# A change to a kernel

A Trainium2 kernel in Tile. Each change is traced through the code before it is run; then its result is given, and at the end why.

## The inputs

From the reference program:

~~~python
D_MODEL = 2048
BATCH = 1
SEQ = 256
DEPTH = 2
CTX_LEN = 256
GRID_W = 64
N_MOD = 6
NORM_EPS = 1e-6
NEG_INF = -1e30
ATTN_HEAD_DIM = 128
ATTN_Q_HEADS = (D_MODEL // 2) // ATTN_HEAD_DIM
ATTN_KV_HEADS = max(1, ATTN_Q_HEADS // 4)
ATTN_GROUP = ATTN_Q_HEADS // ATTN_KV_HEADS
WINDOW = 128
ATTN_BLOCK = 128
ROPE_THETA = 10000.0
GDN_HEAD_DIM = 128
GDN_HEADS = (D_MODEL // 2) // GDN_HEAD_DIM
GDN_CONV = 5
DELTA_CHUNK = 64
N_DIR = 2
FOURIER_GROUPS = 8
FOURIER_GROUP_DIM = D_MODEL // FOURIER_GROUPS
FFN_HIDDEN = -(-(8 * D_MODEL) // (3 * 256)) * 256
ATTN_W = ATTN_Q_HEADS * ATTN_HEAD_DIM
KV_W = ATTN_KV_HEADS * ATTN_HEAD_DIM
GDN_W = GDN_HEADS * GDN_HEAD_DIM
IN_SPLITS = (ATTN_W, KV_W, KV_W, 3 * GDN_W, GDN_W, N_DIR * GDN_HEADS, N_DIR * GDN_HEADS)
IN_WIDTH = sum(IN_SPLITS)
IN_OFFSETS = tuple(int(o) for o in np.cumsum(IN_SPLITS)[:-1])
MIX_WIDTH = ATTN_W + GDN_W
kernel_name = 'hybrid_swa_gdn_fourier_dit_trunk'
~~~

The reference program's inputs, by name, type and shape:

~~~text
x: float32 [1, 256, 2048]
c: float32 [1, 2048]
ctx: float32 [1, 256, 2048]
c_ctx: float32 [2048]
w_ada: float32 [2, 2048, 12288]
b_ada: float32 [2, 12288]
g_pre_mix: float32 [2, 2048]
g_post_mix: float32 [2, 2048]
g_pre_ffn: float32 [2, 2048]
g_post_ffn: float32 [2, 2048]
w_in: float32 [1, 2048, 5664]
w_conv: float32 [1, 5, 3072]
attn_sink: float32 [1, 8]
gdn_a_log: float32 [1, 2, 8]
gdn_dt_bias: float32 [1, 2, 8]
gdn_norm: float32 [1, 128]
w_out_mix: float32 [1, 2048, 2048]
w_fourier: float32 [1, 2048, 2048]
w_gate: float32 [2, 2048, 5632]
w_up: float32 [2, 2048, 5632]
w_down: float32 [2, 5632, 2048]
~~~

## The kernel

This version passes the check below. Parts that the changes do not touch are left out, as marked.

~~~python
import math
from contextlib import ExitStack
import numpy as np
import concourse.bass as bass
import concourse.tile as tile
from concourse import mybir
from concourse._compat import with_exitstack
F32 = mybir.dt.float32
F32R = mybir.dt.float32r
BF16 = mybir.dt.bfloat16
AF = mybir.ActivationFunctionType
ALU = mybir.AluOpType
AX = mybir.AxisListType
P = 128
D = 2048
KC = D // P
SEQ = 256
HID = 5632
NJ = HID // 512
JA = 6
EPS = 1e-6
HD = 128
NEG = -1.0e30
SQ = HD ** -0.5
AHEAD = 1
YS = 1.0
YF = 18
ORATE = 5.0
F0RATE = 3.9
FRATE = 0
F1RATE = 10.0
LD1 = 3
LD2 = 4
LD3 = 3.5
LD4 = 4.5
YSUB = 1.5
MAN = []
MAN2 = []
GATE = 0
PSPLIT = 0
NACT = 2
MSHARE = 1.0
MRATE = 4
WHO = "ddppdd" + "dgdgpd" * 4 + "dg"
PRE = 4
SK_EV = 2
SK_M = 2
SK_P = 3
def ada_split():
    return [(m, k) for k in range(KC) for m in range(2)], WHO
@with_exitstack
def trunk(ctx: ExitStack, tc: tile.TileContext, a: dict, dbg=None, stop=None):
    nc = tc.nc
    if dbg is None:
        dbg = lambda name, ap: None
    sb = ctx.enter_context(tc.tile_pool(name="sb", bufs=1))
    ps = ctx.enter_context(tc.tile_pool(name="ps", bufs=1, space=bass.MemoryType.PSUM))
    dr = ctx.enter_context(tc.tile_pool(name="dr", bufs=2, space=bass.MemoryType.DRAM))
    uid = [0]
    def T(shape, tag, bufs, dt=F32):
        uid[0] += 1
        return sb.tile(list(shape), dt, tag=tag, bufs=bufs, name=f"{tag}_{uid[0]}")
    def C(shape, name, dt=F32):
        return sb.tile(list(shape), dt, tag=name, bufs=1, name=name)
    def big(shape, dt=F32):
        return T(shape, "S16", 4, dt)
    def t4(shape, dt=F32):
        return T(shape, "T4", 2, dt)
    def kch(shape, dt=F32):
        return T(shape, "KCH", 2, dt)
    def ktok(shape, dt=F32):
        return T(shape, "KTOK", 1, dt)
    def vtok(shape, dt=F32):
        return T(shape, "VTOK", 1, dt)
    def zt(shape, dt=F32):
        return T(shape, "ZT", 4, dt)
    def at(shape, dt=F32):
        return T(shape, "A", 2, dt)
    def qch(shape, dt=F32):
        return T(shape, "QCH", 2, dt)
    def e2(shape, dt=F32):
        return T(shape, "E2", 3, dt)
    def c2(shape, dt=F32):
        return T(shape, "C2", 3, dt)
    def acc():
        uid[0] += 1
        return ps.tile([P, 512], F32, tag="acc", bufs=4, name=f"acc_{uid[0]}")
    def sm():
        uid[0] += 1
        return ps.tile([P, 512], F32, tag="sm", bufs=4, name=f"sm_{uid[0]}")
    clock = [0.0]
    def mm(out, l, r, start, stop):
        clock[0] += max(64, int(np.prod(r.shape[1:]))) * (4 if r.dtype == F32 else 1) / 2400.0
        nc.tensor.matmul(out, l, r, start=start, stop=stop)
    def col(n):
        return T([P, 8], "col", 10)[:, 0:n]
    V = nc.vector
    S = nc.scalar
    def split(hi, lo, src):
        S.activation(hi, src, AF.Copy)
        V.tensor_sub(lo, src, hi.bitcast(F32))
    pace = [0.0, 0.0]
    latest = []
    nload = [0]
    def every(us):
        pace[:] = [us, clock[0] + us]
    pool_share = [0, 0]
    ahead = []
    seq = []
    def load_w(src, n=1024):
        if not seq and not ahead:
            return load_w1(src, n)
        while seq and len(ahead) < 1 + AHEAD:
            ahead.append(load_w1(seq.pop(0)))
        return ahead.pop(0)
    def load_w1(src, n=1024):
        nload[0] += 1
        raw = T([P, 1024], "araw", 2) if not pace[0] and nload[0] % 5 > 2 else T([P, 1024], "raw", 3)
        nc.sync.dma_start(raw[:, :n], src)
        out = []
        for c in range(0, n, 512):
            w = min(512, n - c)
            hi = T([P, 512], "whi", 4, F32R)
            lo = T([P, 512], "wlo", 4, F32R)
            S.activation(hi[:, :w], raw[:, c:c + w], AF.Copy)
            pool_share[1] += pool_share[0]
            eng = V
            if pool_share[1] >= 1.0:
                pool_share[1] -= 1.0
                eng = nc.gpsimd
            eng.tensor_sub(lo[:, :w], raw[:, c:c + w], hi[:, :w].bitcast(F32))
# ... lines 132 to 134 left out
    ident = C([P, P], "ident")
# ... lines 136 to 162 left out
    gains = C([P, 4, 2, KC], "gains")
# ... lines 164 to 168 left out
    dy = dr.tile([2, 2, 8, 4, 32, 32], F32, tag="dy", name="dy", bufs=1)
# ... lines 170 to 176 left out
    nc.gpsimd.dma_start(gnorm, a["gnorm"])
    def bcast_cols(dst, cols):
        n = len(cols)
        for q in range(0, n, 4):
            p = sm()
            m = min(4, n - q)
            for i in range(m):
                mm(p[:, i * P:(i + 1) * P], cols[q + i].to_broadcast([P, P]), ident, True, True)
            S.activation(dst(q, m), p[:, 0:m * P], AF.Copy)
# ... lines 186 to 190 left out
    bcast_cols(lambda q, m: ccb[q // 8][:, (q % 8) * P:(q % 8 + m) * P],
               [c2c[:, k, 1:2] for k in range(KC)])
    def ada_dot(w, rows, dst, junk):
        V.scalar_tensor_tensor(out=junk, in0=w, scalar=1.0, in1=rows, op0=ALU.mult,
                               op1=ALU.mult, accum_out=dst)
# ... lines 196 to 215 left out
    def bg(n):
        for _ in range(n):
            if ada_n[0] < 320:
                next(ada_it)
                ada_n[0] += 1
    def ada_until(mods):
        bg(max(0, 32 * mods - ada_n[0]))
    def rstd(ssq, n, dim):
        r = col(n)
        v = col(n)
        V.tensor_scalar(v, ssq, 1.0 / dim, EPS, ALU.mult, ALU.add)
        S.activation(r, v, AF.Sqrt)
        V.reciprocal(r, r)
        q = col(n)
        V.tensor_tensor(out=q, in0=r, in1=r, op=ALU.mult)
        V.tensor_tensor(out=q, in0=q, in1=v, op=ALU.mult)
        V.tensor_scalar(q, q, -0.5, 1.5, ALU.mult, ALU.add)
        V.tensor_tensor(out=r, in0=r, in1=q, op=ALU.mult)
        return r
# ... lines 235 to 240 left out
    def sraw():
        tag, n = (("araw", 2), ("OG", 2), ("ZT", 4))[nraw[0] % 3]
        nraw[0] += 1
        return T([P, 1024], tag, n)
# ... lines 245 to 283 left out
        src = (xt, ct)[i // 2][:, i % 2]
        nc.sync.dma_start(src, (a["x"], a["ctx"])[i // 2][i % 2])
        S.activation(kch([P, D], BF16), src, AF.Square, accum_out=ssq[:, i:i + 1])
    r0 = rstd(ssq, 4, D)
    dg = c2([P, 2, 2, P])
# ... lines 289 to 293 left out
        for i, src in enumerate((ct, xt)):
# ... lines 295 to 298 left out
    hT = [[big([P, KC, SEQ], F32R) for _ in range(2)] for _ in range(2)]
    def mod_h(scale, shift, src, hi, lo, eng=V):
        S.activation(hi, src, AF.Identity, scale=scale, bias=shift)
        tmp = T([P, 256], "K1", 3)
        eng.tensor_scalar(tmp, src, scale, shift, ALU.mult, ALU.add)
        eng.tensor_sub(lo, tmp, hi.bitcast(F32))
    def mm3(out, w, wsl, s, k, first, last, off):
        wh, wl = w
        o = out[:, off:off + 256]
        mm(o, wh[:, wsl], hT[s][0][:, k, :], first, False)
        mm(o, wl[:, wsl], hT[s][0][:, k, :], False, False)
        mm(o, wh[:, wsl], hT[s][1][:, k, :], False, last)
    def mm3w(out, w, wsl, k, first, last):
        mm3(out, w, wsl, 1, k, first, False, 0)
        mm3(out, w, wsl, 0, k, False, last, 256)
# ... lines 314 to 316 left out
    def mod_k(k):
        V.tensor_tensor(out=mk[:, k], in0=aacc[:, k, :, :, 0], in1=aacc[:, k, :, :, 1], op=ALU.add)
        V.tensor_tensor(out=mk[:, k], in0=mk[:, k], in1=bada[:, 0, 0:2, k:k + 1].to_broadcast([P, 2, 2]), op=ALU.add)
        V.tensor_scalar(sc1[:, k], mk[:, k, 1], 1.0, gains[:, 0, 0, k:k + 1], ALU.add, ALU.mult)
        for s in range(2):
            mod_h(sc1[:, k, s:s + 1], mk[:, k, 0, s:s + 1], xnT[k // 2][:, k % 2, (1 - s) * 256:(2 - s) * 256],
                  hT[s][0][:, k], hT[s][1][:, k], nc.gpsimd)
    wk = {}
    def proj_k(k):
        w = wk.pop(k)
        for b in range(4):
            mm3w(p0[b], w[0], slice(b * P, (b + 1) * P), k, k == 0, k == KC - 1)
        mm3(p0q, w[1], slice(0, P), 0, k, k == 0, False, 0)
        mm3(p0q, w[1], slice(P, 2 * P), 0, k, False, k == KC - 1, 256)
        mm3w(pab[0:32], w[1], slice(2 * P, 2 * P + 32), k, k == 0, k == KC - 1)
# ... lines 332 to 354 left out
        V.tensor_tensor(out=l, in0=x, in1=l, op=ALU.subtract)
        V.tensor_scalar(l, l, -1e-3, 1e-3, ALU.max, ALU.min)
        V.scalar_tensor_tensor(out=y, in0=l, scalar=1.0, in1=y, op0=ALU.add, op1=ALU.mult)
# ... lines 358 to 365 left out
    V.tensor_tensor(out=zz[:, 0], in0=pv[:, :, 0:16],
                    in1=smallr[:, 0:1, :].to_broadcast([P, 4, 16]), op=ALU.add)
# ... lines 368 to 370 left out
    V.tensor_tensor(out=za, in0=za, in1=zz, op=ALU.min)
    za = exp_fine(za, [P, 2, 4, 16])
    S.activation(za, za, AF.Ln, bias=1.0)
    V.scalar_tensor_tensor(out=zz, in0=zz, scalar=0.0, in1=za, op0=ALU.max, op1=ALU.add)
    ea = exp_fine(smallr[:, 1, :], [P, 16])
    gg = C([P, 4, 8, 2], "gg")
    V.scalar_tensor_tensor(out=gg.rearrange("p c h d -> p c (h d)"), in0=zz[:, 0], scalar=-1.0,
                           in1=ea.unsqueeze(1).to_broadcast([P, 4, 16]), op0=ALU.mult, op1=ALU.mult)
# ... lines 379 to 386 left out
    for d in range(2):
        gd = T([P, 32], "gd", 2)
        V.tensor_copy(gd.rearrange("p (c h) -> p c h", c=4), gg[:, :, :, d])
        mm(pgc[:, d * 32:(d + 1) * 32], tri[:, d, :], gd, True, True)
        mm(pgc[:, 64 + d * 32:96 + d * 32], ones, gd, True, True)
        V.tensor_copy(gc[:, :, :, d], pgc[:, d * 32:(d + 1) * 32].rearrange("p (c h) -> p c h", c=4))
        V.tensor_copy(gl[:, :, :, d], pgc[:, 64 + d * 32:96 + d * 32].rearrange("p (c h) -> p c h", c=4))
    V.scalar_tensor_tensor(out=lbmg.rearrange("p c h d -> p c (h d)"), in0=zz[:, 1], scalar=-1.0,
                           in1=gc.rearrange("p c h d -> p c (h d)"), op0=ALU.mult, op1=ALU.subtract)
    S.activation(egc, gc, AF.Exp)
    S.activation(egl, gl, AF.Exp)
    def conv_silu(p, blk, dst, n):
        ca = c2([P, n, 256])
        pv = p[:, 0:n * 256].rearrange("p (s t) -> p s t", s=n)
        S.activation(ca, pv, AF.Copy, scale=wconv[:, blk, 2:3])
        for j in (0, 1, 3, 4):
            o = j - 2
            lo, hi = max(0, -o), min(256, 256 - o)
            V.scalar_tensor_tensor(out=ca[:, :, lo:hi], in0=pv[:, :, lo + o:hi + o],
                                   scalar=wconv[:, blk, j:j + 1], in1=ca[:, :, lo:hi],
                                   op0=ALU.mult, op1=ALU.add)
        S.activation(dst, ca.rearrange("p s t -> p (s t)"), AF.Silu)
    ogdn = [None, None]
    heads = {}
    lens = C([P, 4, 2, 6], "lens")
    fins_left = {g: 6 for g in range(4)}
    dK = dr.tile([4, P, 2, 512], F32, tag="dK", name="dK", bufs=1)
    dKt = dr.tile([4, P, 2, 512], F32, tag="dKt", name="dKt", bufs=1)
    dVt = dr.tile([4, P, 2, 512], F32, tag="dVt", name="dVt", bufs=1)
    dQ = dr.tile([4, P, 2, 256], F32, tag="dQ", name="dQ", bufs=1)
    def turn(src, dst):
        p = sm()
        for c in range(4):
            nc.tensor.transpose(p[:, c * P:(c + 1) * P], src[:, c * P:(c + 1) * P], ident)
        S.activation(dst, p, AF.Copy)
        return dst
    def fin_k(g, hh, p, H=None):
        kc = e2([P, 512]) if H is None else H["K"][:, hh]
        conv_silu(p, 8 + 2 * g + hh, kc, 2)
        if H is None:
            S.dma_start(dK[g][:, hh], kc)
        yield YF
        kt = turn(kc, e2([P, 512]) if H is None else H["Kt"][:, hh].rearrange("p c f -> p (c f)"))
        if H is None:
            S.dma_start(dKt[g][:, hh], kt)
        sq = c2([P, 4, HD])
        kv_ = kt.rearrange("p (c f) -> p c f", c=4)
        V.tensor_tensor(out=sq, in0=kv_, in1=kv_, op=ALU.mult)
        V.tensor_reduce(out=lens[:, g, hh, 0:4], in_=sq, op=ALU.add, axis=AX.X)
        fins_left[g] -= 1
    def fin_v(g, hh, p, H=None):
        vc = e2([P, 512]) if H is None else H["V"][:, hh]
        conv_silu(p, 16 + 2 * g + hh, vc, 2)
        yield YF
        if H is None:
            S.dma_start(dVt[g][:, hh], turn(vc, e2([P, 512])))
        else:
            turn(vc, H["Vt"][:, hh].rearrange("p c f -> p (c f)"))
        fins_left[g] -= 1
    def fin_q(g, hh, p, H=None):
        qc = c2([P, 256]) if H is None else H["Q"][:, hh]
        conv_silu(p, 2 * g + hh, qc, 1)
        if H is None:
            S.dma_start(dQ[g][:, hh], qc)
        yield YF
        sq = T([P, 256], "K1", 3)
        V.tensor_tensor(out=sq, in0=qc, in1=qc, op=ALU.mult)
        yield 3
        pq = sm()
        for c in range(2):
            mm(pq[:, c:c + 1], sq[:, c * P:(c + 1) * P], ones[:, 0:1], True, True)
        V.tensor_copy(lens[:, g, hh, 4:6], pq[:, 0:2])
        fins_left[g] -= 1
    todo = []
    done = set()
    def add(gen, name=None):
        todo.append([gen, clock[0], name])
    def step():
        while pace[0] and pace[1] <= clock[0]:
            pace[1] += pace[0]
            bg(1)
        for t in list(todo):
            if t[1] <= clock[0]:
                d = next(t[0], None)
                if d is None:
                    todo.remove(t)
                    done.add(t[2])
                else:
                    t[1] = clock[0] + d * YS
    def drain(name=None):
        while todo and (name is None or name not in done):
            clock[0] = max(clock[0], min(t[1] for t in todo))
            step()
    def gdn_proj(g):
        for fin, base, n in ((fin_k, 8, 2), (fin_v, 16, 2), (fin_q, 0, 1)):
            for hh in range(2):
                p = acc()
                for hf in range(2):
                    w = load_w(a["w_gdn"][base + 2 * g + hh, hf])
                    for kk in range(8):
                        k = hf * 8 + kk
                        sl = slice(kk % 4 * P, (kk % 4 + 1) * P)
                        if n == 2:
                            mm3w(p, w[kk // 4], sl, k, k == 0, k == KC - 1)
                        else:
                            mm3(p, w[kk // 4], sl, 0, k, k == 0, k == KC - 1, 0)
                        step()
                add(fin(g, hh, p))
        add(gdn_a(g), f"a{g}")
        add(gdn_b(g), f"b{g}")
    def bl(i, n=32):
        return slice(n * i, n * i + n)
    def gdn_a(g):
        while fins_left[g] or (g > 0 and f"a{g - 1}" not in done) or (g > 1 and f"b{g - 2}" not in done):
            yield 1
        if g == 0:
            K, Q = H["K"], H["Q"]
        else:
            K, Q = kch([P, 2, 512]), qch([P, 2, 256])
            S.dma_start(K, dK[g])
            S.dma_start(Q, dQ[g])
        hs = slice(2 * g, 2 * g + 2)
        gs = T([P, 128], "gsc", 2)
        off = [0]
        def sc_(*shape):
            n = int(np.prod(shape))
            v = gs[:, off[0]:off[0] + n]
            off[0] += n
            if len(shape) == 2:
                return v.rearrange("p (c h) -> p c h", c=shape[0])
            return v.rearrange("p (c h d) -> p c h d", c=shape[0], h=shape[1])
# ... lines 518 to 523 left out
        S.activation(rk, lk, AF.Exp, scale=-0.5)
        S.activation(nk, lk[:, 2:4], AF.Exp, scale=0.5)
        S.activation(rq, lq, AF.Exp, scale=-0.5)
# ... lines 527 to 533 left out
        V.tensor_tensor(out=so2, in0=nk, in1=rq, op=ALU.mult)
# ... lines 535 to 538 left out
        V.tensor_tensor(out=dvs, in0=B, in1=gl[:, :, hs, :], op=ALU.add)
        S.activation(dvs, dvs, AF.Exp)
        prow = sm()
        for c in range(4):
            nc.tensor.transpose(prow[0:4, c * P:(c + 1) * P], R[:, c].rearrange("p h d -> p (h d)"), ident)
        split(rowhl[0:4], rowhl[32:36], prow[0:4, :])
        yield 3
        Z = [zt([P, 4, 2, P]) for _ in range(2)]
        Zv = [Z[d].rearrange("p c h f -> p (c h) f") for d in range(2)]
        A = at([P, 2, 2, 2, P])
        for hh in range(2):
            pg = sm()
            for c in range(4):
                cs = slice(c * P, (c + 1) * P)
                mm(pg[:, cs], K[:, hh, cs], K[:, hh, cs], True, True)
            pk = sm()
            for c in range(2):
                mm(pk[:, c * P:(c + 1) * P], K[:, hh, 256 + c * P:256 + (c + 1) * P],
                   Q[:, hh, c * P:(c + 1) * P], True, True)
            for d in range(2):
                q = hh * 2 + d
                pe = sm()
                mm(pe, selr[:, q, :], rowhl, True, False)
                for c in range(4):
                    mm(pe[:, c * P:(c + 1) * P], identb, maskd[d], False, c == 3)
                E = e2([P, 4, P])
# ... lines 565 to 576 left out
        dz = dr.tile([2, 8, 4, 32, 32], F32, tag="dz", name=f"dz{g}")
        S.dma_start(dz.rearrange("d e b r c -> (b r) (d e) c"), Zc.rearrange("p d e c -> p (d e) c"))
        YZ = t4([P, 4, 16, 16])
# ... lines 580 to 587 left out
        V.tensor_tensor(out=Zc.rearrange("p d e c -> p (d e) c"), in0=Zc.rearrange("p d e c -> p (d e) c"),
                        in1=off16.unsqueeze(1).to_broadcast([P, 16, 32]), op=ALU.mult)
        yield LD2
        Y = Y2[:, 0]
# ... lines 592 to 606 left out
    def gdn_b(g):
        while f"a{g}" not in done or (g > 0 and f"b{g - 1}" not in done):
            yield 1
        H = heads[g]
# ... lines 611 to 613 left out
        YD = t4([P, 2, 2, 8, 32])
# ... lines 615 to 704 left out
        St = T([P, 4, HD], "St", 1)
        for t in range(4):
# ... lines 707 to 759 left out
            yield 2
    def proj(warr, npair, lhs, tiles):
        out = {t: acc() for t in tiles}
        for kp in range(npair):
            for kk, (wh, wl) in enumerate(load_w(warr[kp])):
                k = 2 * kp + kk
                for t in tiles:
                    h, l = lhs(k, t)
                    mm(out[t], h, wh, k == 0, False)
                    mm(out[t], h, wl, False, False)
                    mm(out[t], l, wh, False, k == 2 * npair - 1)
                    step()
        return out
    def lhs_x(k, t):
        return tuple(hT[0][i][:, k, t * P:(t + 1) * P] for i in range(2))
    def lhs_kv(k, t):
        s, u = (1, t) if t < 2 else (0, t - 2)
        return tuple(hT[s][i][:, k, u * P:(u + 1) * P] for i in range(2))
    rope = C([P, 2, 3, 64], "rope")
    nc.gpsimd.dma_start(rope, a["k_rope"])
    def do_rope(dst, src, nh, t):
        sv = src.rearrange("p (h f) -> p h f", f=64)
        dv_ = dst.rearrange("p (h f) -> p h f", f=64)
        tmp = e2([P, nh * 2, 64])
        V.tensor_tensor(out=dv_, in0=sv, in1=rope[:, t, 0:1, :].to_broadcast([P, nh * 2, 64]), op=ALU.mult)
        V.tensor_tensor(out=tmp[:, 0::2], in0=sv[:, 1::2], in1=rope[:, t, 1:2, :].to_broadcast([P, nh, 64]), op=ALU.mult)
        V.tensor_tensor(out=tmp[:, 1::2], in0=sv[:, 0::2], in1=rope[:, t, 2:3, :].to_broadcast([P, nh, 64]), op=ALU.mult)
        V.tensor_tensor(out=dv_, in0=dv_, in1=tmp, op=ALU.add)
    dq = dr.tile([2, P, 4, 256], F32, tag="dq", name="dq", bufs=1)
    dk = dr.tile([P, 2, 4, P], F32, tag="dk", name="dk", bufs=1)
    dvv = dr.tile([P, 4, 256], F32, tag="dv", name="dvv", bufs=1)
    dzs = dr.tile([2, 2, P, 512], F32, tag="dzs", name="dzs", bufs=1)
# ... lines 792 to 807 left out
    def fin_qr(kv, pq_):
        for t in range(2):
            qr = c2([P, 512])
            do_rope(qr, pq_[t], 4, t)
            yield 4
            p = sm()
            for h in range(4):
                nc.tensor.transpose(p[:, h * P:(h + 1) * P], qr[:, h * P:(h + 1) * P], ident)
            qs = c2([P, 4, P])
            S.activation(qs.rearrange("p h f -> p (h f)"), p, AF.Copy)
            nc.gpsimd.dma_start(dq[kv][:, :, t * P:(t + 1) * P], qs)
    def fin_z(hf, pz):
        for t in range(2):
            zs = c2([P, 512])
            S.activation(zs, pz[t], AF.Silu)
            nc.gpsimd.dma_start(dzs[hf, t], zs)
        yield 1
    att = {}
    def attend(kv):
        for hp in range(2):
# ... lines 828 to 836 left out
            for i in range(2):
                h = kv * 4 + hp * 2 + i
                for t in range(2):
# ... lines 840 to 855 left out
                    for c in range(4):
                        nc.tensor.transpose(p[:, c * P:(c + 1) * P], pr[:, c * P:(c + 1) * P], ident)
                    PT = e2([P, 4, P])
                    S.activation(PT.rearrange("p c f -> p (c f)"), p, AF.Copy)
                    yield 1
                    po = sm()
                    for c in range(4):
                        mm(po[:, 0:P], att["V"][:, c, kv * P:(kv + 1) * P], PT[:, c, :], c == 0, c == 3)
                    ts_ = slice(t * P, (t + 1) * P)
                    split(mrg[0][:, h, ts_], mrg[1][:, h, ts_], po[:, 0:P])
    H = dict(K=kch([P, 2, 512]), Kt=ktok([P, 2, 4, HD]), Vt=vtok([P, 2, 4, HD]), Q=qch([P, 2, 256]), V=zt([P, 2, 512]))
    heads[0] = H
# ... lines 868 to 871 left out
    add(gdn_b(0), "b0")
    every(MRATE)
    pool_share[0] = MSHARE
    seq.extend(a["w_att"][0, j] for j in range(8))
    for g in range(1, 4):
        seq.extend(a["w_gdn"][b + 2 * g + hh, hf] for b in (8, 16, 0) for hh in range(2) for hf in range(2))
    seq.extend(a["w_att"][i, j] for i in range(1, 5) for j in range(8))
    if MAN:
        man = tc.manual_schedule(engines={getattr(mybir.EngineType, e) for e in MAN})
        man.__enter__()
    add(fin_kv(proj(a["w_att"][0], 8, lhs_kv, range(4))), "kv")
    for g in range(1, 4):
        gdn_proj(g)
    for kv in range(2):
        add(fin_qr(kv, proj(a["w_att"][1 + kv], 8, lhs_x, range(2))), f"q{kv}")
    mrg = [big([P, KC, SEQ], F32R) for _ in range(2)]
    def attend_later(kv):
        while not {"b2", "kv", f"q{kv}"} <= done:
            yield 1
        if not att:
            att["kT"] = zt([P, 2, 512])
            nc.gpsimd.dma_start(att["kT"], dk.rearrange("p h c f -> p h (c f)"))
            att["V"] = zt([P, 4, 256])
            nc.gpsimd.dma_start(att["V"], dvv)
        yield from attend(kv)
    for kv in range(2):
        add(attend_later(kv))
    for hf in range(2):
        add(fin_z(hf, proj(a["w_att"][3 + hf], 8, lhs_x, range(2))))
    drain()
    if MAN:
        man.__exit__(None, None, None)
    if MAN2:
        ctx.enter_context(tc.manual_schedule(engines={getattr(mybir.EngineType, e) for e in MAN2}))
    for hf in range(2):
        zs = zt([P, 2, 4, HD])
        sz = col(8)
        for t in range(2):
            nc.gpsimd.dma_start(zs[:, t].rearrange("p h f -> p (h f)"), dzs[hf, t])
            o = ogdn[t][:, hf * 4:hf * 4 + 4]
            sq = e2([P, 4, HD])
            V.tensor_tensor(out=sq, in0=o, in1=o, op=ALU.mult)
            V.tensor_reduce(out=sz[:, t * 4:t * 4 + 4], in_=sq, op=ALU.add, axis=AX.X)
        rz = rstd(sz, 8, HD)
        for t in range(2):
            for h in range(4):
                V.scalar_tensor_tensor(out=zs[:, t, h], in0=ogdn[t][:, hf * 4 + h], scalar=rz[:, t * 4 + h:t * 4 + h + 1],
                                       in1=zs[:, t, h], op0=ALU.mult, op1=ALU.mult)
        for hp in range(2):
            p = sm()
            for i in range(2):
                for t in range(2):
                    nc.tensor.transpose(p[:, i * 256 + t * P:i * 256 + t * P + P], zs[:, t, hp * 2 + i], ident)
            h = 8 + hf * 4 + hp * 2
            hi = mrg[0][:, h:h + 2].rearrange("p h f -> p (h f)")
            lo = mrg[1][:, h:h + 2].rearrange("p h f -> p (h f)")
            S.activation(hi, p, AF.Copy, scale=gnorm)
            tmp = e2([P, 512])
            V.tensor_scalar_mul(tmp, p, gnorm)
            V.tensor_sub(lo, tmp, hi.bitcast(F32))
    dbg("mrg", mrg[0].bitcast(F32))
    if stop == "mrg":
        return
    def make_row(gate, gain):
        gcol = T([P, KC], "gcol", 1)
        V.tensor_tensor(out=gcol, in0=gate, in1=gain, op=ALU.mult)
        rows = [T([P, 1024], "OG", 2) for _ in range(2)]
        bcast_cols(lambda q, m: rows[q // 8][:, (q % 8) * P:(q % 8 + m) * P], [gcol[:, k:k + 1] for k in range(KC)])
        return rows
    def evac_y(pt, y, ssy, n, add, rows):
        for t, p in pt.items():
            dst = y[:, t, n * 512:(n + 1) * 512]
            if ssy is None:
                S.activation(dst, p, AF.Copy)
                continue
            src = p
            if add:
                V.tensor_tensor(out=dst, in0=p, in1=dst, op=ALU.add)
                src = dst
            S.activation(T([P, 512], "K1", 3, BF16), src, AF.Square, accum_out=ssy[:, t, n:n + 1])
            V.tensor_tensor(out=dst, in0=src, in1=rows[n // 2][:, (n % 2) * 512:(n % 2) * 512 + 512], op=ALU.mult)
    def out_proj(warr, npair, lhs, y, rows, add, x, mods, emit=None):
        ssy = T([P, 2, 4], "ssy", 2)
        sq = T([P, 2, 2], "s4", 2)
        for n in range(4):
            if n == 3:
                every(0)
                ada_until(mods)
                pool_share[0] = PSPLIT
            for tiles in (((0, 1),) if n < 3 else ((0,), (1,))):
                evac_y(proj(warr(n), npair, lhs, tiles), y, ssy, n, add, rows)
                if n < 3:
                    continue
                t = tiles[0]
                s1 = col(1)
                V.tensor_reduce(out=s1, in_=ssy[:, t], op=ALU.add, axis=AX.X)
                r = rstd(s1, 1, D)
                for h in range(2):
                    sl = slice(h * 1024, (h + 1) * 1024)
                    V.scalar_tensor_tensor(out=x[:, t, sl], in0=y[:, t, sl], scalar=r, in1=x[:, t, sl],
                                           op0=ALU.mult, op1=ALU.add)
                    if emit is None:
                        S.activation(y[:, t, sl], x[:, t, sl], AF.Square, accum_out=sq[:, t, h:h + 1])
                    else:
                        emit(t, sl)
        return sq
    def pre_norm(x, s4, l, m, gain):
        sc = T([P, KC], "psc", 1)
        V.scalar_tensor_tensor(out=sc, in0=mc[:, l, m + 1], scalar=1.0, in1=gain, op0=ALU.add, op1=ALU.mult)
        hi, lo = big([P, KC, SEQ], F32R), big([P, KC, SEQ], F32R)
        dg = T([P, 2, P], "K1", 3)
        def piece(t):
            s1 = col(1)
            V.tensor_reduce(out=s1, in_=s4[:, t], op=ALU.add, axis=AX.X)
            r = rstd(s1, 1, D)
            V.tensor_scalar_mul(dg[:, t], ident, r)
            ts_ = slice(t * P, (t + 1) * P)
            for k4 in range(KC // 4):
                p = sm()
                for i in range(4):
                    k = k4 * 4 + i
                    mm(p[:, i * P:(i + 1) * P], x[:, t, k * P:(k + 1) * P], dg[:, t], True, True)
                md = e2([P, 4, P])
                for i in range(4):
                    k = k4 * 4 + i
                    scale, shift, src = sc[:, k:k + 1], mc[:, l, m, k:k + 1], p[:, i * P:(i + 1) * P]
                    if i < NACT:
                        S.activation(md[:, i], src, AF.Identity, scale=scale, bias=shift)
                    else:
                        V.tensor_scalar(md[:, i], src, scale, shift, ALU.mult, ALU.add)
                ks = slice(k4 * 4, k4 * 4 + 4)
                S.activation(hi[:, ks, ts_], md, AF.Copy)
                V.tensor_sub(lo[:, ks, ts_], md, hi[:, ks, ts_].bitcast(F32))
        return hi, lo, piece
    def ffn(l, x, s4, y, rows_of, us, emit=None):
        hi, lo, piece = pre_norm(x, s4, l, 3, gains[:, 2, l])
        hsl = lambda k, t: (hi[:, k, t * P:(t + 1) * P], lo[:, k, t * P:(t + 1) * P])
        tags = [t4, t4, at, at, kch, kch, ktok, vtok, zt, zt, zt, zt]
        def fin_hid(sg, pu, hh, hl):
            hv = [c2([P, 512]) for t in range(2)]
            for t in range(2):
                V.tensor_tensor(out=hv[t], in0=sg[t], in1=pu[t], op=ALU.mult)
            yield 3
            for t in range(2):
                p = sm()
                for i in range(4):
                    nc.tensor.transpose(p[:, i * P:(i + 1) * P], hv[t][:, i * P:(i + 1) * P], ident)
                pv = p.rearrange("p (i f) -> p i f", i=4)
                S.activation(hh[:, :, t * P:(t + 1) * P], pv, AF.Copy)
                V.tensor_sub(hl[:, :, t * P:(t + 1) * P], pv, hh[:, :, t * P:(t + 1) * P].bitcast(F32))
        for part in range(2):
            js = list(range(JA)) if part == 0 else list(range(JA, NJ))
            hid = []
            for ji, j in enumerate(js):
                if j == 0:
                    pg = {}
                    for t in range(2):
                        piece(t)
                        pg.update(proj(a["w_gu"][l, 0, 0], 8, hsl, (t,)))
                    every(us)
                    pool_share[0] = 0.0
                else:
                    pg = proj(a["w_gu"][l, j, 0], 8, hsl, range(2))
                sg = []
                for t in range(2):
                    g_ = e2([P, 512])
                    S.activation(g_, pg[t], AF.Silu)
                    sg.append(g_)
                pu = proj(a["w_gu"][l, j, 1], 8, hsl, range(2))
                hid.append((tags[2 * ji]([P, 4, SEQ], F32R), tags[2 * ji + 1]([P, 4, SEQ], F32R)))
                add(fin_hid(sg, pu, *hid[-1]))
            def lhs_h(k, t):
                return tuple(hid[k // 4][i][:, k % 4, t * P:(t + 1) * P] for i in range(2))
            if part == 0:
                for n in range(4):
                    evac_y(proj(a["w_dn"][l, n, 0:2 * JA], 2 * JA, lhs_h, range(2)), y, None, n, False, None)
        return out_proj(lambda n: a["w_dn"][l, n, 2 * JA:], 2 * len(js), lhs_h, y, rows_of(), True, x, 6 if l == 0 else 10, emit)
    pool_share[0] = 0.0
    every(ORATE)
    ada_until(1)
    xr = big([P, 2, D])
    for t in range(2):
        nc.sync.dma_start(xr[:, t], a["x"][t])
    rows = make_row(mc[:, 0, 2], gains[:, 1, 0])
    yb = big([P, 2, D])
    lhs_m = lambda k, t: tuple(mrg[i][:, k, t * P:(t + 1) * P] for i in range(2))
    s4 = out_proj(lambda n: a["w_out"][n], 8, lhs_m, yb, rows, False, xr, 3)
    dbg("x1", xr)
    if stop == "x1":
        return
    def rows_0():
        ada_until(4)
        return make_row(mc[:, 0, 5], gains[:, 3, 0])
    s4 = ffn(0, xr, s4, yb, rows_0, F0RATE)
    dbg("x2", xr)
    if stop == "x2":
        return
    hi, lo, piece = pre_norm(xr, s4, 1, 0, gains[:, 0, 1])
    for t in range(2):
        piece(t)
    dft = []
    og = lambda shape, dt: T(shape, "OG", 2, dt)
    for f, n in ((og, 516), (og, 516), (e2, 512), (e2, 512), (c2, 512), (c2, 512)):
        dft.append(f([P, n], F32R))
    raw = T([P, 1024], "raw", 3)
    nc.sync.dma_start(raw[:, 0:516], a["k_dft_d"].rearrange("p k n -> p (k n)"))
    split(dft[0], dft[1], raw[:, 0:516])
    for i in range(2):
        raw = T([P, 1024], "raw", 3)
        nc.sync.dma_start(raw[:, 0:512], a["k_dft_l"][:, i].rearrange("p k n -> p (k n)"))
        split(dft[2 + 2 * i], dft[3 + 2 * i], raw[:, 0:512])
    ndl = [T([P, 512], "rw", 2, F32R) for _ in range(2)]
    for i in range(2):
        V.tensor_scalar_mul(ndl[i], dft[4 + i].bitcast(F32), -1.0)
    DD = [t.rearrange("p (k n) -> p k n", k=2) for t in dft[0:2]]
    CL = [t.rearrange("p (k n) -> p k n", k=2) for t in dft[2:4]]
    SL = [t.rearrange("p (k n) -> p k n", k=2) for t in dft[4:6]]
    NS = [t.rearrange("p (k n) -> p k n", k=2) for t in ndl]
    three = ((0, 0), (0, 1), (1, 0))
    yt = []
    hh_ = (hi, lo)
    for g2 in range(4):
        yh = (t4, t4, kch, kch)[g2]([P, 4, SEQ], F32R)
        yl = (at, at, ktok, vtok)[g2]([P, 4, SEQ], F32R)
        yt.append((yh, yl))
        for gi in range(2):
            g = g2 * 2 + gi
            ab_h, ab_l = zt([P, 2, 258], F32R), zt([P, 2, 258], F32R)
            for t in range(2):
                p = sm()
                i = 0
                for kc in range(2):
                    for x_, y_ in three:
                        mm(p[:, 0:258], hh_[x_][:, 2 * g + kc, t * P:(t + 1) * P], DD[y_][:, kc, :], i == 0, i == 5)
                        i += 1
                split(ab_h[:, t], ab_l[:, t], p[:, 0:258])
            ab = (ab_h, ab_l)
            p = sm()
            for st_ in range(2):
                i = 0
                for t in range(2):
                    for off, mat in ((0, CL), (129, NS if st_ == 0 else SL)):
                        for x_, y_ in three:
                            mm(p[:, st_ * 256:(st_ + 1) * 256], ab[x_][:, t, off + st_:off + st_ + P], mat[y_][:, t, :],
                               i == 0, i == 11)
                            i += 1
            split(yh[:, 2 * gi:2 * gi + 2].rearrange("p h f -> p (h f)"),
                  yl[:, 2 * gi:2 * gi + 2].rearrange("p h f -> p (h f)"), p)
    every(FRATE)
    pool_share[0] = 0.0
    ada_until(7)
    rows = make_row(mc[:, 1, 2], gains[:, 1, 1])
    lhs_f = lambda k, t: tuple(yt[k // 4][i][:, k % 4, t * P:(t + 1) * P] for i in range(2))
    s4 = out_proj(lambda n: a["w_four"][n], 8, lhs_f, yb, rows, False, xr, 9)
    dbg("x3", xr)
    if stop == "x3":
        return
    def rows_1():
        ada_until(10)
        return make_row(mc[:, 1, 5], gains[:, 3, 1])
    ffn(1, xr, s4, yb, rows_1, F1RATE, emit=lambda t, sl: nc.sync.dma_start(a["out"][t][:, sl], xr[:, t, sl]))
def consts():
    f = np.float32
    k = {}
    k["k_ident"] = np.eye(P, dtype=f)
    i = np.arange(P)
    up = (i[:, None] <= i[None, :]).astype(f)
    k["k_tri"] = np.ascontiguousarray(np.stack([up, up.T], 1))
    sel = np.zeros((36, 4, P), f)
    for q in range(4):
        sel[q, q] = sel[32 + q, q] = 1
    k["k_sel"] = sel
    off = np.zeros((4, 2, 16, 2, 16), f)
    off[:, 0, :, 1] = 1
    k["k_off16"] = off.reshape(P, 32)
    inv = 10000.0 ** (-np.arange(32, dtype=np.float64) / 32)
    rows = np.repeat(np.arange(SEQ // 64), 64)
    cols = np.tile(np.arange(64), SEQ // 64)
    ang = np.concatenate([rows[:, None] * inv, cols[:, None] * inv], -1)
    cs, sn = np.cos(ang), np.sin(ang)
    rope = np.stack([cs, -sn, sn], 0).reshape(3, 2, P, 64).transpose(2, 1, 0, 3)
    k["k_rope"] = np.ascontiguousarray(rope).astype(f)
    d = np.arange(256)
    m = np.arange(129)
    ph = 2 * np.pi * ((d[:, None] * m[None, :]) % 256) / 256
    C_, S_ = np.cos(ph), np.sin(ph)
    S_[:, 0] = 0
    S_[:, 128] = 0
    dd = np.concatenate([C_, S_], 1).reshape(2, P, 258).transpose(1, 0, 2)
    k["k_dft_d"] = np.ascontiguousarray(dd).astype(f)
    ph = 2 * np.pi * ((d[:, None] * d[None, :]) % 256) / 256
    cl, sl = np.cos(ph) / 256, np.sin(ph) / 256
    dl = np.stack([cl, sl, -sl], 0).reshape(3, 2, P, 256).transpose(2, 0, 1, 3)
    k["k_dft_l"] = np.ascontiguousarray(dl).astype(f)
    return k
def prep(inp):
# ... lines 1168 to 1175 left out
    o["b_ada"] = c(g["b_ada"].reshape(2, 6, KC, P).transpose(3, 0, 1, 2))
    o["gains"] = c(np.stack([g["g_pre_mix"], g["g_post_mix"], g["g_pre_ffn"], g["g_post_ffn"]], 0)
                   .reshape(4, 2, KC, P).transpose(3, 0, 1, 2))
    wa = g["w_ada"].reshape(2, D, 6, KC, P)
    order, who = ada_split()
    pl, dl = [], []
    for (m, k), f in zip(order, who):
        blk = wa[0, :, m, k, :]
        if f == "p":
            pl.append(blk.reshape(2, 8, P, P).transpose(0, 2, 1, 3).reshape(2, P, 1024))
        else:
            dl.append(blk.T.reshape(P, 2, 1024).transpose(1, 0, 2))
    o["ada_p"] = c(np.stack(pl, 0))
    for l in range(2):
        for m in range(2 if l == 0 else 0, 6):
            for k in range(KC):
                dl.append(wa[l, :, m, k, :].T.reshape(P, 2, 1024).transpose(1, 0, 2))
    o["ada_d"] = c(np.stack(dl, 0))
    w = g["w_in"][0]
# ... lines 1195 to 1198 left out
    g0 = np.stack([g0[:, 1], g0[:, 2], g0[:, 0]], 1).reshape(D, 768)
    ab = w[:, 5632:5664].reshape(D, 2, 2, 8).transpose(0, 1, 3, 2).reshape(D, 32)
    o["w_g0"] = c(np.concatenate([g0, ab], 1).reshape(KC, P, 800))
    o["w_att"] = c(np.stack(blocks, 0).reshape(5, 8, 2, P, 512).transpose(0, 1, 3, 2, 4).reshape(5, 8, P, 1024))
    o["w_conv"] = c(g["w_conv"][0].reshape(5, 24, P).transpose(2, 1, 0))
# ... lines 1204 to 1206 left out
    def nk(wm, nn):
        kk = wm.shape[0] // 256
        return c(wm.reshape(kk, 2, P, nn, 512).transpose(3, 0, 2, 1, 4).reshape(nn, kk, P, 1024))
    o["w_out"] = nk(g["w_out_mix"][0], 4)
    wf = g["w_fourier"][0].reshape(8, 256, D)
    wf = np.concatenate([wf[:, :128], wf[:, :127:-1]], 1).reshape(D, D)
    o["w_four"] = nk(wf, 4)
    o["w_gu"] = c(np.stack([np.stack([nk(g["w_gate"][l], NJ), nk(g["w_up"][l], NJ)], 1) for l in range(2)], 0))
    o["w_dn"] = c(np.stack([nk(g["w_down"][l], 4) for l in range(2)], 0))
    return o
_INS = ['x', 'c', 'ctx', 'c_ctx', 'w_ada', 'b_ada', 'g_pre_mix', 'g_post_mix', 'g_pre_ffn', 'g_post_ffn',
        'w_in', 'w_conv', 'attn_sink', 'gdn_a_log', 'gdn_dt_bias', 'gdn_norm', 'w_out_mix', 'w_fourier',
        'w_gate', 'w_up', 'w_down']
def kernel(**inputs):
# ... lines 1221 to 1225 left out
    for n, v in arrays.items():
        a[n] = nc.dram_tensor(f"in_{n}", v.shape, mybir.dt.from_np(v.dtype), kind="ExternalInput").ap()
    a["out"] = nc.dram_tensor("out", (2, P, D), F32, kind="ExternalOutput").ap()
# ... lines 1229 to 1233 left out
~~~

## The check

Each version is built for the chip and then run in the instruction-level simulator with its race detector on. The run must end, and the outputs must be finite and agree with the reference within bounds. A version can fail by a data race, a semaphore race, a deadlock, NaN or inf, wrong values, a read of memory that it has not written, or a refusal by the build. The simulator fills memory that was never written with NaN and refuses most reads of bytes that still belong to an earlier tile. Tile gives a tile its slot at its first write; tiles of one tag take their slots in the order in which the code first writes them, while other ready work may be reordered; a deadlock over slots is found when the kernel is built.

## Change 1, to the kernel above

~~~diff
--- before.py
+++ after.py
@@ -26,7 +26,7 @@
 YS = 1.0
 YF = 18
 ORATE = 5.0
-F0RATE = 3.9
+F0RATE = 4.1
 FRATE = 0
 F1RATE = 10.0
 LD1 = 3
@@ -37,10 +37,14 @@
 MAN = []
 MAN2 = []
 GATE = 0
+YEV = 1.3
+YSQ = 2.0
+YH1 = 1.5
+YH2 = 3
 PSPLIT = 0
 NACT = 2
 MSHARE = 1.0
-MRATE = 4
+MRATE = 4.0
 WHO = "ddppdd" + "dgdgpd" * 4 + "dg"
 PRE = 4
 SK_EV = 2
@@ -474,6 +478,8 @@
                 else:
                     t[1] = clock[0] + d * YS
     def drain(name=None):
+        if name in done:
+            return
         while todo and (name is None or name not in done):
             clock[0] = max(clock[0], min(t[1] for t in todo))
             step()
@@ -938,53 +944,69 @@
         rows = [T([P, 1024], "OG", 2) for _ in range(2)]
         bcast_cols(lambda q, m: rows[q // 8][:, (q % 8) * P:(q % 8 + m) * P], [gcol[:, k:k + 1] for k in range(KC)])
         return rows
-    def evac_y(pt, y, ssy, n, add, rows):
+    def evac_y(t, p, y, ssy, n, add_, rows):
+        dst = y[:, t, n * 512:(n + 1) * 512]
+        if ssy is None:
+            S.activation(dst, p, AF.Copy)
+            return
+        src = p
+        if add_:
+            V.tensor_tensor(out=dst, in0=p, in1=dst, op=ALU.add)
+            src = dst
+        S.activation(T([P, 512], "K1", 3, BF16), src, AF.Square, accum_out=ssy[:, t, n:n + 1])
+        V.tensor_tensor(out=dst, in0=src, in1=rows[n // 2][:, (n % 2) * 512:(n % 2) * 512 + 512], op=ALU.mult)
+    def fin_y(pt, *args):
+        yield YEV
         for t, p in pt.items():
-            dst = y[:, t, n * 512:(n + 1) * 512]
-            if ssy is None:
-                S.activation(dst, p, AF.Copy)
-                continue
-            src = p
-            if add:
-                V.tensor_tensor(out=dst, in0=p, in1=dst, op=ALU.add)
-                src = dst
-            S.activation(T([P, 512], "K1", 3, BF16), src, AF.Square, accum_out=ssy[:, t, n:n + 1])
-            V.tensor_tensor(out=dst, in0=src, in1=rows[n // 2][:, (n % 2) * 512:(n % 2) * 512 + 512], op=ALU.mult)
-    def out_proj(warr, npair, lhs, y, rows, add, x, mods, emit=None):
+            evac_y(t, p, *args)
+            yield 0.7
+    def out_proj(warr, npair, lhs, y, rows, add_, x, mods, emit=None):
         ssy = T([P, 2, 4], "ssy", 2)
-        sq = T([P, 2, 2], "s4", 2)
-        for n in range(4):
-            if n == 3:
-                every(0)
-                ada_until(mods)
-                pool_share[0] = PSPLIT
-            for tiles in (((0, 1),) if n < 3 else ((0,), (1,))):
-                evac_y(proj(warr(n), npair, lhs, tiles), y, ssy, n, add, rows)
-                if n < 3:
-                    continue
-                t = tiles[0]
-                s1 = col(1)
-                V.tensor_reduce(out=s1, in_=ssy[:, t], op=ALU.add, axis=AX.X)
-                r = rstd(s1, 1, D)
-                for h in range(2):
-                    sl = slice(h * 1024, (h + 1) * 1024)
-                    V.scalar_tensor_tensor(out=x[:, t, sl], in0=y[:, t, sl], scalar=r, in1=x[:, t, sl],
-                                           op0=ALU.mult, op1=ALU.add)
-                    if emit is None:
-                        S.activation(y[:, t, sl], x[:, t, sl], AF.Square, accum_out=sq[:, t, h:h + 1])
-                    else:
-                        emit(t, sl)
-        return sq
-    def pre_norm(x, s4, l, m, gain):
+        dg = T([P, 4, P], "St", 1)
+        def tail(t, p):
+            yield 0.3
+            evac_y(t, p, y, ssy, 3, add_, rows)
+            yield 1.0
+            s1 = col(1)
+            V.tensor_reduce(out=s1, in_=ssy[:, t], op=ALU.add, axis=AX.X)
+            r = rstd(s1, 1, D)
+            sq = col(2)
+            for h in range(2):
+                sl = slice(h * 1024, (h + 1) * 1024)
+                V.scalar_tensor_tensor(out=x[:, t, sl], in0=y[:, t, sl], scalar=r, in1=x[:, t, sl],
+                                       op0=ALU.mult, op1=ALU.add)
+                if emit is None:
+                    S.activation(y[:, t, sl], x[:, t, sl], AF.Square, accum_out=sq[:, h:h + 1])
+                else:
+                    emit(t, sl)
+            if emit is not None:
+                return
+            yield YSQ
+            s1 = col(1)
+            V.tensor_reduce(out=s1, in_=sq, op=ALU.add, axis=AX.X)
+            r = rstd(s1, 1, D)
+            V.tensor_scalar_mul(dg[:, t], ident, r)
+            yield 0.5
+        for n in range(3):
+            add(fin_y(proj(warr(n), npair, lhs, range(2)), y, ssy, n, add_, rows), f"y{n}")
+        every(0)
+        ada_until(mods)
+        pool_share[0] = PSPLIT
+        for t in range(2):
+            p = proj(warr(3), npair, lhs, (t,))
+            for n in range(3):
+                drain(f"y{n}")
+            add(tail(t, p[t]), f"tail{t}")
+        for n in range(3):
+            done.discard(f"y{n}")
+        return dg
+    def pre_norm(x, dg, l, m, gain):
         sc = T([P, KC], "psc", 1)
         V.scalar_tensor_tensor(out=sc, in0=mc[:, l, m + 1], scalar=1.0, in1=gain, op0=ALU.add, op1=ALU.mult)
         hi, lo = big([P, KC, SEQ], F32R), big([P, KC, SEQ], F32R)
-        dg = T([P, 2, P], "K1", 3)
         def piece(t):
-            s1 = col(1)
-            V.tensor_reduce(out=s1, in_=s4[:, t], op=ALU.add, axis=AX.X)
-            r = rstd(s1, 1, D)
-            V.tensor_scalar_mul(dg[:, t], ident, r)
+            drain(f"tail{t}")
+            done.discard(f"tail{t}")
             ts_ = slice(t * P, (t + 1) * P)
             for k4 in range(KC // 4):
                 p = sm()
@@ -1002,16 +1024,23 @@
                 ks = slice(k4 * 4, k4 * 4 + 4)
                 S.activation(hi[:, ks, ts_], md, AF.Copy)
                 V.tensor_sub(lo[:, ks, ts_], md, hi[:, ks, ts_].bitcast(F32))
-        return hi, lo, piece
-    def ffn(l, x, s4, y, rows_of, us, emit=None):
-        hi, lo, piece = pre_norm(x, s4, l, 3, gains[:, 2, l])
-        hsl = lambda k, t: (hi[:, k, t * P:(t + 1) * P], lo[:, k, t * P:(t + 1) * P])
+                yield
+        made = [[piece(t), 0] for t in range(2)]
+        def hsl(k, t):
+            while made[t][1] < min(KC, (k // 4 + 2) * 4):
+                next(made[t][0])
+                made[t][1] += 4
+            return hi[:, k, t * P:(t + 1) * P], lo[:, k, t * P:(t + 1) * P]
+        return hsl
+    def ffn(l, x, dg, y, rows_of, us, emit=None):
+        hsl = pre_norm(x, dg, l, 3, gains[:, 2, l])
         tags = [t4, t4, at, at, kch, kch, ktok, vtok, zt, zt, zt, zt]
         def fin_hid(sg, pu, hh, hl):
+            yield YH1
             hv = [c2([P, 512]) for t in range(2)]
             for t in range(2):
                 V.tensor_tensor(out=hv[t], in0=sg[t], in1=pu[t], op=ALU.mult)
-            yield 3
+            yield YH2
             for t in range(2):
                 p = sm()
                 for i in range(4):
@@ -1026,7 +1055,6 @@
                 if j == 0:
                     pg = {}
                     for t in range(2):
-                        piece(t)
                         pg.update(proj(a["w_gu"][l, 0, 0], 8, hsl, (t,)))
                     every(us)
                     pool_share[0] = 0.0
@@ -1039,13 +1067,17 @@
                     sg.append(g_)
                 pu = proj(a["w_gu"][l, j, 1], 8, hsl, range(2))
                 hid.append((tags[2 * ji]([P, 4, SEQ], F32R), tags[2 * ji + 1]([P, 4, SEQ], F32R)))
-                add(fin_hid(sg, pu, *hid[-1]))
+                add(fin_hid(sg, pu, *hid[-1]), f"hid{j}")
             def lhs_h(k, t):
+                drain(f"hid{js[k // 4]}")
                 return tuple(hid[k // 4][i][:, k % 4, t * P:(t + 1) * P] for i in range(2))
             if part == 0:
                 for n in range(4):
-                    evac_y(proj(a["w_dn"][l, n, 0:2 * JA], 2 * JA, lhs_h, range(2)), y, None, n, False, None)
-        return out_proj(lambda n: a["w_dn"][l, n, 2 * JA:], 2 * len(js), lhs_h, y, rows_of(), True, x, 6 if l == 0 else 10, emit)
+                    add(fin_y(proj(a["w_dn"][l, n, 0:2 * JA], 2 * JA, lhs_h, range(2)), y, None, n, False, None))
+        r = out_proj(lambda n: a["w_dn"][l, n, 2 * JA:], 2 * len(js), lhs_h, y, rows_of(), True, x, 6 if l == 0 else 10, emit)
+        for j in range(NJ):
+            done.discard(f"hid{j}")
+        return r
     pool_share[0] = 0.0
     every(ORATE)
     ada_until(1)
@@ -1055,20 +1087,31 @@
     rows = make_row(mc[:, 0, 2], gains[:, 1, 0])
     yb = big([P, 2, D])
     lhs_m = lambda k, t: tuple(mrg[i][:, k, t * P:(t + 1) * P] for i in range(2))
-    s4 = out_proj(lambda n: a["w_out"][n], 8, lhs_m, yb, rows, False, xr, 3)
+    for n in range(5):
+        seq.extend(a["w_out"][min(n, 3), j] for j in range(8))
+    for l in range(2):
+        if l == 1:
+            for n in range(5):
+                seq.extend(a["w_four"][min(n, 3), j] for j in range(8))
+        for j in range(NJ):
+            for i in (0, 0, 1) if j == 0 else (0, 1):
+                seq.extend(a["w_gu"][l, j, i, q] for q in range(8))
+            if j == JA - 1:
+                seq.extend(a["w_dn"][l, n, q] for n in range(4) for q in range(2 * JA))
+        for n in range(5):
+            seq.extend(a["w_dn"][l, min(n, 3), q] for q in range(2 * JA, 2 * NJ))
+    dg = out_proj(lambda n: a["w_out"][n], 8, lhs_m, yb, rows, False, xr, 3)
     dbg("x1", xr)
     if stop == "x1":
         return
     def rows_0():
         ada_until(4)
         return make_row(mc[:, 0, 5], gains[:, 3, 0])
-    s4 = ffn(0, xr, s4, yb, rows_0, F0RATE)
+    dg = ffn(0, xr, dg, yb, rows_0, F0RATE)
     dbg("x2", xr)
     if stop == "x2":
         return
-    hi, lo, piece = pre_norm(xr, s4, 1, 0, gains[:, 0, 1])
-    for t in range(2):
-        piece(t)
+    hsl = pre_norm(xr, dg, 1, 0, gains[:, 0, 1])
     dft = []
     og = lambda shape, dt: T(shape, "OG", 2, dt)
     for f, n in ((og, 516), (og, 516), (e2, 512), (e2, 512), (c2, 512), (c2, 512)):
@@ -1089,47 +1132,54 @@
     NS = [t.rearrange("p (k n) -> p k n", k=2) for t in ndl]
     three = ((0, 0), (0, 1), (1, 0))
     yt = []
-    hh_ = (hi, lo)
-    for g2 in range(4):
-        yh = (t4, t4, kch, kch)[g2]([P, 4, SEQ], F32R)
-        yl = (at, at, ktok, vtok)[g2]([P, 4, SEQ], F32R)
-        yt.append((yh, yl))
-        for gi in range(2):
-            g = g2 * 2 + gi
-            ab_h, ab_l = zt([P, 2, 258], F32R), zt([P, 2, 258], F32R)
+    abs_ = {}
+    def over_d(g):
+        ab = abs_[g] = [zt([P, 2, 258], F32R) for _ in range(2)]
+        for t in range(2):
+            p = sm()
+            i = 0
+            for kc in range(2):
+                src = hsl(2 * g + kc, t)
+                for x_, y_ in three:
+                    mm(p[:, 0:258], src[x_], DD[y_][:, kc, :], i == 0, i == 5)
+                    i += 1
+            split(ab[0][:, t], ab[1][:, t], p[:, 0:258])
+    def over_l(g):
+        ab = abs_.pop(g)
+        p = sm()
+        for st_ in range(2):
+            i = 0
             for t in range(2):
-                p = sm()
-                i = 0
-                for kc in range(2):
+                for off, mat in ((0, CL), (129, NS if st_ == 0 else SL)):
                     for x_, y_ in three:
-                        mm(p[:, 0:258], hh_[x_][:, 2 * g + kc, t * P:(t + 1) * P], DD[y_][:, kc, :], i == 0, i == 5)
+                        mm(p[:, st_ * 256:(st_ + 1) * 256], ab[x_][:, t, off + st_:off + st_ + P], mat[y_][:, t, :],
+                           i == 0, i == 11)
                         i += 1
-                split(ab_h[:, t], ab_l[:, t], p[:, 0:258])
-            ab = (ab_h, ab_l)
-            p = sm()
-            for st_ in range(2):
-                i = 0
-                for t in range(2):
-                    for off, mat in ((0, CL), (129, NS if st_ == 0 else SL)):
-                        for x_, y_ in three:
-                            mm(p[:, st_ * 256:(st_ + 1) * 256], ab[x_][:, t, off + st_:off + st_ + P], mat[y_][:, t, :],
-                               i == 0, i == 11)
-                            i += 1
-            split(yh[:, 2 * gi:2 * gi + 2].rearrange("p h f -> p (h f)"),
-                  yl[:, 2 * gi:2 * gi + 2].rearrange("p h f -> p (h f)"), p)
+        yh, yl = yt[g // 2]
+        gi = g % 2
+        split(yh[:, 2 * gi:2 * gi + 2].rearrange("p h f -> p (h f)"),
+              yl[:, 2 * gi:2 * gi + 2].rearrange("p h f -> p (h f)"), p)
+    for g in range(9):
+        if g < 8:
+            if g % 2 == 0:
+                yt.append(((t4, t4, kch, kch)[g // 2]([P, 4, SEQ], F32R), (at, at, ktok, vtok)[g // 2]([P, 4, SEQ], F32R)))
+            over_d(g)
+        if g > 0:
+            over_l(g - 1)
     every(FRATE)
     pool_share[0] = 0.0
     ada_until(7)
     rows = make_row(mc[:, 1, 2], gains[:, 1, 1])
     lhs_f = lambda k, t: tuple(yt[k // 4][i][:, k % 4, t * P:(t + 1) * P] for i in range(2))
-    s4 = out_proj(lambda n: a["w_four"][n], 8, lhs_f, yb, rows, False, xr, 9)
+    dg = out_proj(lambda n: a["w_four"][n], 8, lhs_f, yb, rows, False, xr, 9)
     dbg("x3", xr)
     if stop == "x3":
         return
     def rows_1():
         ada_until(10)
         return make_row(mc[:, 1, 5], gains[:, 3, 1])
-    ffn(1, xr, s4, yb, rows_1, F1RATE, emit=lambda t, sl: nc.sync.dma_start(a["out"][t][:, sl], xr[:, t, sl]))
+    ffn(1, xr, dg, yb, rows_1, F1RATE, emit=lambda t, sl: nc.sync.dma_start(a["out"][t][:, sl], xr[:, t, sl]))
+    drain()
 def consts():
     f = np.float32
     k = {}
~~~

### Trace

1. The hunks, in order.
 - Constants: `F0RATE` 4.1, new `YEV`, `YSQ`, `YH1`, `YH2`; `MRATE` keeps its value.
 - `drain`: a new early return on `name in done`.
 - `evac_y` handles one tile; `fin_y` defers it, so `acc` banks live longer. `add` becomes `add_`, so the scheduler's `add` is callable there.
 - `out_proj`: `dg` in tag `St`, `tail` generators, names `y0..y2`, `tail0`, `tail1`.
 - `pre_norm`: `piece` becomes a generator pulled by `hsl`.
 - `ffn`: names `hid{j}`, `lhs_h` drains them, `fin_hid` yields first.
 - Main: `seq` lists the later weights.
 - Fourier: `over_d`/`over_l`, one group apart, tags `ZT`, `T4`, `A`, `KCH`, `KTOK`, `VTOK`.
 - End: a final `drain()`.

2. Weight order first, since `load_w` ignores its argument while `seq` is non-empty. `out_proj` calls `proj` for n = 0, 1, 2 and then twice with `warr(3)`, five in all; `a["w_out"][min(n, 3), j]` for n in range(5) gives 0, 1, 2, 3, 3. In `ffn`, j = 0 takes gate twice (t = 0, 1), then up: `(0, 0, 1)`. After j = 5 the part-0 down blocks are q 0..11 for four n, then j = 6..10, then q 12..21 five times. With NJ = 11 and `len(js)` = 5, `2 * len(js)` is 10 pairs, matching 22 − 12. The queues agree. `n` defaults to 1024 and all these blocks are 1024 wide.

3. `dg = T([P, 4, P], "St", 1)` is 2048 bytes per partition, the same as the `[P, 4, HD]` `St` tile. `dg[:, t]` is [P, P], and `V.tensor_scalar_mul(dg[:, t], ident, r)` writes it before `piece(t)` reads it, because `piece` opens with `drain(f"tail{t}")`. In `ffn` the next `out_proj` writes its own `dg` only in its tails, after every `hsl` call, so the old one is free. No slot cycle here.

4. `hsl(k, t)`: for k = 0 the bound is min(16, 8), so two pieces are made (k4 = 0, 1); k = 4 gives 12; k = 8 gives 16; k = 15 stays at 16. Each `next` reaches a `yield` after its writes of `hi`/`lo`, and the fourth piece is still a yield, so no `StopIteration`. The columns read are always written earlier in the code.

5. Fourier: two `ab` tiles per group and `over_l(g - 1)` after `over_d(g)` make four `ZT` tiles live, equal to the four slots. `over_d(2)` reuses those of group 0, whose last read, in `over_l(0)`, was emitted before. That closes.

6. Deferred evacuation: can `acc` run out? Two banks are held by a pending `fin_y`, two by the running `proj`. The next `proj` writes its banks only after the earlier pair is read. One `proj` has 32 steps in the 8-pair case, each at least 3·512/2400 = 0.64 µs, about 20 µs. `fin_y` needs 1.3 + 0.7 µs, so it is emitted within that `proj`. The same holds for `tail0`, whose emission falls in the t = 1 projection.

7. Now `drain`. The new lines are `if name in done: return`, with the default `name=None`. What does `done` hold? `step` executes `done.add(t[2])` for every finished generator, and `t[2]` is the name given to `add`, default `None`. `gdn_proj` runs `add(fin(g, hh, p))` without a name for g = 1, 2, 3. Those finish after one or two yields (`YF` = 18 µs, 3 µs), while one `gdn_proj` spends about 51 µs. So `None in done` is true well before the attention projections that follow `gdn_proj`. The old loop condition had `name is None or ...`, which protected the nameless call; the early return does not.

8. Which nameless calls follow? The first printed one after `fin_z` is `drain()` after `add(fin_z(hf, proj(a["w_att"][3 + hf], 8, lhs_x, range(2))))` for hf = 0, 1.
 - hf = 0: `fin_z(0)` is added, then 32 steps of the next `proj` run it, and `dzs[0]` is written.
 - hf = 1: `proj` returns, `fin_z(1)` is added, and no `step()` follows. Only `drain()` would have run it, and that returns at once.
 The body of `fin_z(1)`, with `nc.gpsimd.dma_start(dzs[hf, t], zs)`, has emitted nothing.

9. Does anything between there and the reader run a step? `MAN` and `MAN2` are empty. The next loop issues `nc.gpsimd.dma_start(zs[:, t]..., dzs[hf, t])`, vector work, `rstd`, transposes and `split`-like writes. `mm` advances nothing in `todo`, and `nc.tensor.transpose` does not either. So for hf = 1 the DMA reads `dzs[1, 0]` and `dzs[1, 1]`, 128 × 512 fp32 each, before any instruction in the code has written them. Dependencies follow emission order, so the later `fin_z(1)` write (first step of `out_proj`) becomes a write after that read. No schedule repairs it. `dzs` is a one-buffer DRAM tile with a single use, so those bytes hold the NaN fill.

10. The consequence: what depends on that read is `V.scalar_tensor_tensor(out=zs[:, t, h], ...)`, through the transposes `mrg` heads 12..15, and `w_out`.

11. Other work left in `todo` at that point: `attend_later` and `gdn_b(3)`. The yields in `attend` and `gdn_b` are partly left out, so whether they had ended cannot be told. If `attend` had not, `mrg` would also be read too soon. If `gdn_b(3)` had not, and `ogdn` sits in tag `OG` (lines left out), `rows` would wait for slots while its broadcasts hold the `sm` banks, a possible cycle. Neither is needed for the finding.

12. The last `drain()` is dead as well. In `ffn(1, ...)`, `tail1` is added after the final `proj`, and nothing steps it; its `emit(t, sl)` calls never run, so `out[1]` stays unwritten. That is a second certain fault, met later. The named drains (`y{n}`, `tail{t}`, `hid{j}`) still work, because they test strings and are discarded after use.

13. Weighing: the weight queue, `dg`, `hsl`, the Fourier slots and the PSUM banks close. The certain fault met first is the read of `dzs[1]` before its only writer is emitted. Its visible sign may be called NaN instead, and a slot deadlock at build is possible if `gdn_b(3)` was pending. The forecast is a failure as a read of memory never written, with NaN as the nearest alternative.

Verdict before the run: it reads memory that it has not written, or goes out of bounds (chance of passing: 3 in 100).

### Result

The version produced NaN or inf.

~~~text
NonfiniteError: dzs_1779 has 65536 nan elements, 100%
~~~

## Trying a fix

Steps 7 to 9 found this fault: `None in done` makes nameless `drain()` return. `dzs_1779` is the DRAM tile read before `fin_z(1)` is emitted; 65536 is 128 × 512, one `dzs[1, t]` block. Guarding the early return also restores the final `drain()` of step 12.

~~~diff
--- before.py
+++ after.py
@@ -479,5 +479,5 @@
                     t[1] = clock[0] + d * YS
     def drain(name=None):
-        if name in done:
+        if name is not None and name in done:
             return
         while todo and (name is None or name not in done):
~~~

With `None` exempt, `drain()` empties `todo`, so both `dzs[1, t]` writes come before their reads, and the last call emits `tail1`. Named drains keep their shortcut. The hidden risk is in the later sections: `dft` claims both `OG` slots before `tail1` is emitted and reads `rows[1]`. That evacuation does not depend on `dft`, so reordering should free the slot. A pass is likely. Chance of passing: 80 in 100.

The patched version passed the check.

The run confirms that exempting `None` is enough: the section after `fin_z` gets its data, and nothing in the later sections fails. The feared wait of `dft` for an `OG` slot did not stop the run. It was not run on a chip. The patch cures the fault and gives up nothing. The early return, which the loop condition `name not in done` already covers for named calls, stays.

## Why change 1 failed

The deciding rule comes from the code: the program is built in emission order, and a generator's body exists only once it is stepped. The old loop condition `name is None or name not in done` protected the passing kernel. A chip would be harmed too: by the code, `zs` is loaded before its data is stored, and the `emit` stores of `tail1` are never built (not run).

The trace in hindsight. The right cause was reached, and step 8 decided it, on step 7's `None in done`. The kind was not: step 13's "a failure as a read of memory never written" is false as to how it shows, since the message reports NaN in `dzs`; the trace had ranked that only as "the nearest alternative". Recounted and sound: about 51 µs for one `gdn_proj`, 32 steps for a two-tile `proj`, heads 12 to 15. Step 11 rested on left-out lines of `attend` and `gdn_b`. Its possible slot cycle did not stop the build, because the simulator ran; whether `attend` was still pending stays open. Step 12's second fault, `tail1` never stepped, is real by the code, and the patched version lacks it, because its final `drain()` runs.

To carry over. When an early return tests a name in a set, check the default `None`: if unnamed tasks also record `None` there, the call meant to finish everything does nothing. Then find each reader placed after such a call whose writer may not have been stepped far enough to be emitted by then.
